# A change to a kernel

A Trainium2 kernel in Tile. Each change is traced through the code before it is run; then its result is given, and at the end why.

## The inputs

From the reference program:

~~~python
D_MODEL = 1024
BATCH = 1
SEQ = 1024
DEPTH = 1
HEAD_DIM = 64
D_MIX = D_MODEL
D_A = (3 * D_MIX) // 8
D_B = (D_MIX - D_A) // 2
D_C = D_MIX - D_A - D_B
H_A = D_A // HEAD_DIM
H_B = D_B // HEAD_DIM
H_C = D_C // HEAD_DIM
DECAY_LORA = 64
AAA_LORA = 64
N_SHIFT = 3 * D_A + DECAY_LORA + AAA_LORA
N_IN = N_SHIFT + 3 * D_B + 3 * D_C + H_C + D_MIX
BLOCK = 128
NORM_EPS = 1e-6
GN_EPS = 64e-5
kernel_name = "hybrid_rwkv7_stickbreak_fox"
_drawn_inputs = setup_inputs
def setup_inputs(seed: int = 0) -> dict:
    key = jax.random.key(seed)
    ks = jax.random.split(key, 17)
    nrm = jax.random.normal
    f32 = jnp.float32
    return {
        "x": nrm(ks[0], (BATCH, SEQ, D_MODEL), f32),
        "norm_w": 1.0 + 0.02 * nrm(ks[1], (DEPTH, D_MODEL), f32),
        "w_in": nrm(ks[2], (DEPTH, D_MODEL, N_IN), f32) * D_MODEL ** -0.5,
        "b_f": jax.random.uniform(ks[3], (DEPTH, H_C), f32, 1.0, 4.0),
        "mu": jax.random.uniform(ks[4], (DEPTH, N_SHIFT), f32),
        "w0": jax.random.uniform(ks[5], (DEPTH, D_A), f32, -6.0, 1.0),
        "w_up": 0.1 * nrm(ks[6], (DEPTH, DECAY_LORA, D_A), f32),
        "a0": 0.1 * nrm(ks[7], (DEPTH, D_A), f32),
        "a_up": 0.1 * nrm(ks[8], (DEPTH, AAA_LORA, D_A), f32),
        "k_k": 0.85 + 0.05 * nrm(ks[9], (DEPTH, D_A), f32),
        "k_a": 1.0 + 0.05 * nrm(ks[10], (DEPTH, D_A), f32),
        "r_k": 0.1 * nrm(ks[11], (DEPTH, H_A, HEAD_DIM), f32),
        "ln_x_w": 1.0 + 0.02 * nrm(ks[12], (DEPTH, D_A), f32),
        "ln_x_b": 0.02 * nrm(ks[13], (DEPTH, D_A), f32),
        "w_out": nrm(ks[14], (DEPTH, D_MIX, D_MODEL), f32) * D_MIX ** -0.5,
        "final_norm_w": 1.0 + 0.02 * nrm(ks[15], (D_MODEL,), f32),
    }
def setup_inputs(seed=0):
    import zlib
    import numpy as np
    out = dict(_drawn_inputs(seed))
    spreads = {}
    factors = {'norm_w': 3.166,
     'w_up': 4.334,
     'a0': 4.499,
     'k_k': 15.81,
     'k_a': 3.338,
     'ln_x_w': 51.194,
     'ln_x_b': 49.148,
     'final_norm_w': 8.168}
    for name, (base, spread) in spreads.items():
        noise = np.random.default_rng([zlib.crc32(name.encode()), seed]).standard_normal(out[name].shape)
        drawn = base * np.exp(spread * noise) if base else spread * noise
        out[name] = __import__('jax').numpy.asarray(drawn.astype(out[name].dtype))
    for name, factor in factors.items():
        out[name] = (out[name] * factor).astype(out[name].dtype)
    return out
~~~

## The kernel

This version passes the check below. Parts that the changes do not touch are left out, as marked.

~~~python
import math
from contextlib import ExitStack
import concourse.bass as bass
import concourse.tile as tile
from concourse import mybir
from concourse.masks import make_identity
from concourse._compat import with_exitstack
F32 = mybir.dt.float32
F32R = mybir.dt.float32r
BF16 = mybir.dt.bfloat16
I32 = mybir.dt.int32
AF = mybir.ActivationFunctionType
ALU = mybir.AluOpType
PSUM = bass.MemoryType.PSUM
DRAM = bass.MemoryType.DRAM
P = 128
S = 1024
D = 1024
KT = D // P
HD = 64
D_A, D_B, D_C = 384, 320, 320
NORM_EPS = 1e-6
GN_EPS = 64e-5
C = 64
NCH = S // C
# ... lines 26 to 29 left out
C_F, C_G = 3200, 3205
Y_TILES = [
    [(0, 128)], [(128, 128)], [(256, 128)],
    [(384, 128)], [(512, 128)], [(704, 128)], [(832, 128)],
    [(640, 64), (960, 64)],
]
# ... lines 36 to 42 stand in the diff
def pieces(cols):
    out = []
    for s, n in cols:
        if out and out[-1][0] + out[-1][1] == s:
            out[-1] = (out[-1][0], out[-1][1] + n)
        else:
            out.append((s, n))
    return out
def raw(ap):
    return ap.bitcast(F32)
@with_exitstack
def hybrid_trunk(ctx, tc, x, norm_w, w_in, b_f, mu, w0, w_up, a0, a_up, k_k, k_a,
                 r_k, ln_x_w, ln_x_b, w_out, final_norm_w, out, dbg=None):
    nc = tc.nc
    x2, out2 = x[0], out[0]
    dbg = dbg or {}
    cst = ctx.enter_context(tc.tile_pool(name="cst", bufs=1))
    hp = ctx.enter_context(tc.tile_pool(name="hp", bufs=1))
    wp = ctx.enter_context(tc.tile_pool(name="wp", bufs=2))
    yp = ctx.enter_context(tc.tile_pool(name="yp", bufs=1))
    stg = ctx.enter_context(tc.tile_pool(name="stg", bufs=2))
    dr = ctx.enter_context(tc.tile_pool(name="dr", bufs=1, space=DRAM))
    pj = ctx.enter_context(tc.tile_pool(name="pj", bufs=2, space=PSUM))
    ident = cst.tile([P, P], F32, name="ident")
    make_identity(nc, ident)
    identb = cst.tile([P, P], BF16, name="identb")
    nc.vector.tensor_copy(identb[:], ident[:])
    mtmp = cst.tile([P, P], F32, name="mtmp")
    amask = {}
    for kind, op_base in (("b", 0), ("c", 1)):
# ... lines 73 to 76 left out
        amask[kind] = cst.tile([P, P], BF16, name=f"amask_{kind}")
        nc.vector.tensor_copy(amask[kind][:], mtmp[:])
    gmask = cst.tile([P, 2 * C], F32, name="gmask")
    nc.gpsimd.memset(gmask[:], 1.0)
    for half in range(2):
        for inc in range(2):
            g = gmask[half * C:(half + 1) * C, inc * C:(inc + 1) * C]
            nc.gpsimd.affine_select(out=g, in_=g, compare_op=ALU.is_gt, fill=0.0,
                                    base=inc, pattern=[[1, C]], channel_multiplier=-1)
    smask = cst.tile([P, NCH, C + 1], F32, name="smask")
    nc.gpsimd.memset(smask[:], 1.0)
    nc.gpsimd.memset(smask[:, :, 0:1], 0.0)
    blk2 = cst.tile([P, 2], F32, name="blk2")
    blk = cst.tile([P, P], F32, name="blk")
    for t in (blk2, blk):
        nc.gpsimd.memset(t[:], 0.0)
# ... lines 93 to 98 stand in the diff
        nc.vector.tensor_scalar(t.bitcast(I32), v.bitcast(I32), 1, None, ALU.logical_shift_right)
        nc.vector.tensor_scalar(yv.bitcast(I32), t.bitcast(I32), -1.0, float(0x5F3759DF),
                                ALU.mult, ALU.add)
        for it in range(4):
            nc.vector.tensor_tensor(t, yv, yv, ALU.mult)
            nc.vector.scalar_tensor_tensor(t, t, -0.5, v, ALU.mult, ALU.mult)
            nc.vector.scalar_tensor_tensor(v if it == 3 else yv, t, 1.5, yv, ALU.add, ALU.mult)
# ... lines 106 to 108 left out
    at = 0
# ... lines 110 to 123 left out
    def col(name, j):
        return vec[:, vcol[name] + j:vcol[name] + j + 1]
    hh = [hp.tile([P, S], F32R, name=f"hh{k}") for k in range(KT)]
    hl = [hp.tile([P, S], F32R, name=f"hl{k}") for k in range(KT)]
    with tc.tile_pool(name="xs", bufs=4) as xsp, \
            tc.tile_pool(name="px", bufs=2, space=PSUM) as px:
# ... lines 130 to 132 left out
        for half in range(2):
            xn = []
            for i in range(4):
                tok = half * 4 + i
                xt = xsp.tile([P, D], F32, name="xt")
                nc.sync.dma_start(xt[:], x2[tok * P:(tok + 1) * P, :])
                junk = xsp.tile([P, D], F32, name="xjunk", bufs=1)
# ... lines 140 to 147 stand in the diff
                pt = px.tile([P, 512], F32, name="pt", tag="px")
                for i in range(4):
                    nc.tensor.transpose(pt[:, i * P:(i + 1) * P], xn[i][:, k * P:(k + 1) * P],
                                        ident[:])
                sl = slice(half * 512, half * 512 + 512)
                nc.scalar.activation(hh[k][:, sl], pt[:], AF.Copy, scale=col("norm_w", k))
                nc.vector.scalar_tensor_tensor(hl[k][:, sl], pt[:], col("norm_w", k),
                                               raw(hh[k][:, sl]), ALU.mult, ALU.subtract)
    om = cst.tile([P, 13], F32, name="om")
    nc.vector.tensor_scalar(om[:, 0:10], vec[:, vcol["mu"]:vcol["mu"] + 10], -1.0, 1.0,
                            ALU.mult, ALU.add)
    nc.vector.tensor_scalar(om[:, 10:13], vec[:, vcol["k_a"]:vcol["k_a"] + 3], -1.0, 1.0,
                            ALU.mult, ALU.add)
    wv = w_in[0].rearrange("(k p) n -> p k n", p=P)
    def load_w(src, cols):
        n = sum(c[1] for c in cols)
        wr = wp.tile([P, KT, P], F32, name="wr", tag="wr")
        at = 0
# ... lines 166 to 168 left out
        wh = wp.tile([P, KT, P], F32R, name="wh", tag="wh")
        wl = wp.tile([P, KT, P], F32R, name="wl", tag="wl")
# ... lines 171 to 173 left out
    def proj_t(cols, evac):
        n = sum(c[1] for c in cols)
        wh, wl = load_w(wv, cols)
        for half in range(2):
            sl = slice(half * 512, half * 512 + 512)
            ps = pj.tile([P, 512], F32, name="ps", tag="pj")
            for k in range(KT):
                nc.tensor.matmul(ps[:n, :], wh[:, k, :n], hh[k][:, sl], start=(k == 0), stop=False)
                nc.tensor.matmul(ps[:n, :], wh[:, k, :n], hl[k][:, sl], start=False, stop=False)
                nc.tensor.matmul(ps[:n, :], wl[:, k, :n], hh[k][:, sl], start=False,
                                 stop=(k == KT - 1))
            evac(half, ps)
# ... lines 186 to 189 left out
    cd = dr.tile([5, S], F32, name="cd")
    def split_evac(dst):
        def evac(half, ps):
            sl = slice(half * 512, half * 512 + 512)
            th = stg.tile([P, 512], F32R, name="th")
            tl = stg.tile([P, 512], F32R, name="tl")
            nc.scalar.copy(th[:], ps[:])
            nc.vector.tensor_tensor(tl[:], ps[:], raw(th[:]), ALU.subtract)
            for h in range(2):
                hs = slice(h * HD, (h + 1) * HD)
                nc.sync.dma_start(dst[h, 0, :, sl], raw(th[hs, :]))
                nc.sync.dma_start(dst[h, 1, :, sl], raw(tl[hs, :]))
        return evac
    def v_evac(dst):
        def evac(half, ps):
            tv = stg.tile([P, 512], F32, name="tv", bufs=1)
            nc.scalar.copy(tv[:], ps[:])
            pt = pj.tile([P, 512], F32, name="ptv", tag="pj")
            for i in range(4):
                nc.tensor.transpose(pt[:, i * P:(i + 1) * P], tv[:, i * P:(i + 1) * P], ident[:])
            tn = stg.tile([P, 512], F32, name="tn", bufs=1)
            nc.vector.tensor_copy(tn[:], pt[:])
            nc.sync.dma_start(dst[half * 512:half * 512 + 512].rearrange("(i p) c -> p i c", p=P),
                              tn[:].rearrange("p (i c) -> p i c", c=P))
        return evac
    cend = cst.tile([5, 1], F32, name="cend")
    def f_evac(half, ps):
        sl = slice(half * 512, half * 512 + 512)
# ... lines 218 to 224 left out
        nc.vector.tensor_tensor_scan(lf[:], lf[:], lt[:], 0.0 if half == 0 else cend[:],
                                     ALU.add, ALU.subtract)
        nc.vector.tensor_copy(cend[:], lf[:, 511:512])
        nc.vector.tensor_scalar_mul(lt[:], lf[:], -8.0)
        nc.sync.dma_start(cd[:, sl], lt[:])
    def qkv(m):
        cols = lambda w: [(head_cols(w, *hd), HD) for hd in ATT[m]]
# ... lines 232 to 239 stand in the diff
        pc = rctx.enter_context(tc.tile_pool(name="pc", bufs=2, space=PSUM))
        pm = rctx.enter_context(tc.tile_pool(name="pm", bufs=1, space=PSUM))
        def shifted(j, dst):
            m = col("mu", j)
            carry = rk.tile([P, 1], F32, name="carry", bufs=2)
            def evac(half, ps):
                o = half * 512
                nc.scalar.activation(dst[:, o:o + 512], ps[:], AF.Copy, scale=om[:, j:j + 1])
                nc.vector.scalar_tensor_tensor(dst[:, o + 1:o + 512], ps[:, 0:511], m,
                                               dst[:, o + 1:o + 512], ALU.mult, ALU.add)
                if half == 0:
                    nc.vector.tensor_scalar_mul(carry[:], ps[:, 511:512], m)
                else:
                    nc.vector.tensor_tensor(dst[:, o:o + 1], dst[:, o:o + 1], carry[:], ALU.add)
            proj_t([(j * P, P)], evac)
# ... lines 255 to 271 stand in the diff
            for half in range(2):
                sl = slice(half * 512, half * 512 + 512)
                ps = pm.tile([P, 512], F32, name="ps", tag="pm", bufs=1)
                nc.tensor.matmul(ps[:], wlora[0:64, p * P:(p + 1) * P], lo[0:64, sl],
                                 start=True, stop=True)
                nc.scalar.activation(L[:, half * 8:half * 8 + 8, 1:], c3(ps[:]), AF.Sigmoid,
                                     bias=col("w0", p))
                ps = pm.tile([P, 512], F32, name="ps", tag="pm", bufs=1)
# ... lines 280 to 286 stand in the diff
            fdec = rk.tile([P, NCH], F32, name="fdec", bufs=2)
            nc.vector.tensor_tensor(fdec[:, 0:NCH - 1], L[:, 0:NCH - 1, C], L[:, 0:NCH - 1, C // 2],
                                    ALU.subtract)
            nc.vector.tensor_tensor(fdec[:, 0:NCH - 1], fdec[:, 0:NCH - 1], L[:, 1:NCH, C // 2],
                                    ALU.add)
            Lm = rk.tile([P, NCH], F32, name="Lm")
            nc.vector.tensor_copy(Lm[:], L[:, :, C // 2])
            nc.vector.tensor_tensor(L[:], L[:], Lm[:].unsqueeze(2).to_broadcast([P, NCH, C + 1]),
                                    ALU.subtract)
            E1 = rk.tile([P, NCH, C + 1], F32, name="E1")
            nc.scalar.activation(E1[:], L[:], AF.Exp, scale=-QDEC)
# ... lines 298 to 351 stand in the diff
                ws = list(range(4 * g, min(4 * g + 4, NCH + 1)))
                ps = pm.tile([P, 512], F32, name="ps", tag="pm", bufs=1)
                for i, w in enumerate(ws):
                    nc.tensor.transpose(ps[:, i * P:(i + 1) * P], xv[:, w * C:w * C + P], ident[:])
                pv4 = ps[:].rearrange("p (w c) -> p w c", c=P)
                ev = [w for w in ws if w < NCH]
# ... lines 358 to 371 left out
            GA = rk.tile([P, NCH, 2, C], F32, name="GA")
            GR = rk.tile([P, NCH, 2, C], F32, name="GR")
            for g in range(NCH // 4):
                for h in range(2):
                    hs = slice(h * HD, (h + 1) * HD)
                    ps = pg.tile([P, 512], F32, name="ps", tag="pg")
# ... lines 378 to 384 left out
                    for i, G in enumerate((GA, GR)):
                        nc.vector.tensor_tensor(
                            G[:, 4 * g:4 * g + 4, h, :], p4[:, :, i, :],
                            gmask[:, i * C:(i + 1) * C].unsqueeze(1).to_broadcast([P, 4, C]),
                            ALU.mult)
            BKn = BK[:].rearrange("p c a t -> p c (a t)")
            for g in range(NCH // 4):
                ps = pm.tile([P, 512], F32, name="ps", tag="pm", bufs=1)
                for i in range(4):
# ... lines 394 to 410 stand in the diff
                n = H32 - 1 - s
                tmp = LT2[:, 0:s, 0:n]
                nc.vector.tensor_tensor(tmp, LT[:, 0:s, s:s + 1].to_broadcast([64, s, n]),
                                        LT[:, s:s + 1, s + 1:].to_broadcast([64, s, n]), ALU.mult)
                nc.vector.tensor_tensor(LT[:, 0:s, s + 1:], LT[:, 0:s, s + 1:], tmp, ALU.add)
# ... lines 416 to 430 stand in the diff
                    r0 = h * HD
                    nc.tensor.matmul(q1[r0 + H32:r0 + C, c, :], GA[r0:r0 + H32, c, h, H32:],
                                     T1[r0:r0 + H32, c, :], start=True, stop=True)
            for h in range(2):
                r0 = h * HD + H32
                nc.scalar.copy(T1[r0:r0 + H32], q1[r0:r0 + H32])
            q2 = pg.tile([P, NCH, H32], F32, name="q2", tag="pg")
            for c in range(NCH):
# ... lines 439 to 461 stand in the diff
                else:
                    px_ = pc.tile([P, C], F32, name="px_", tag="pc")
                    for h in range(2):
                        hs = slice(h * HD, (h + 1) * HD)
                        nc.tensor.matmul(px_[hs, :], AR[hs, c, 0, :], st[hs, :], start=True, stop=True)
                    Xt = rk.tile([P, C], F32, name="Xt", bufs=2)
                    nc.vector.tensor_tensor(Xt[:], px_[:], Z[:, c, :], ALU.add)
                    X = Xt[:]
# ... lines 470 to 476 stand in the diff
                    pst = pc.tile([P, C], F32, name="pst", tag="pc")
                    for h in range(2):
                        hs = slice(h * HD, (h + 1) * HD)
                        nc.tensor.matmul(pst[hs, :], BKn[:, c, hs], UV[:, c, h, :],
                                         start=True, stop=True)
                    sn = rk.tile([P, C], F32, name="sn", bufs=3)
# ... lines 483 to 489 left out
                for h in range(2):
                    hs = slice(h * HD, (h + 1) * HD)
                    if c > 0:
                        nc.tensor.matmul(yt[hs, c % 8, :], st[hs, :], AR[hs, c, 1, :],
                                         start=True, stop=False)
                    nc.tensor.matmul(yt[hs, c % 8, :], UV[:, c, h, :], GR[:, c, h, :],
                                     start=(c == 0), stop=True)
                if c < NCH - 1:
# ... lines 498 to 517 stand in the diff
        pz = actx.enter_context(tc.tile_pool(name="pz", bufs=3, space=PSUM))
# ... lines 519 to 529 stand in the diff
            for z in range(2):
                zs = slice(z * HD, (z + 1) * HD)
                nc.sync.dma_start(raw(KS[zs]), kd[m][:, z].rearrange("h c t -> c h t"))
            for hl_ in range(2):
                for z in range(2):
                    zs = slice(z * HD, (z + 1) * HD)
                    nc.sync.dma_start(raw(QS[zs, :, hl_, :]), qd[m][:, hl_].rearrange("h c t -> c h t"))
            nc.sync.dma_start(VS[:], vd[m][:].rearrange("(j p) c -> p j c", p=P))
# ... lines 538 to 657 stand in the diff
def kernel(**inputs):
    import numpy as _np
    import concourse.bacc as _bacc
    import concourse.tile as _tile
# ... lines 662 to 665 left out
    for name in _INS:
        a = _np.ascontiguousarray(inputs[name])
        arrays[f"in_{name}_dram"] = a
        args.append(nc.dram_tensor(f"in_{name}_dram", a.shape, _mybir.dt.from_np(a.dtype),
                                   kind="ExternalInput").ap())
    for i, (shape, dtype) in enumerate(_OUTS):
        dt = _mybir.dt.from_np(_np.dtype(dtype))
        args.append(nc.dram_tensor(f"out_{i}_dram", shape, dt, kind="ExternalOutput").ap())
# ... lines 674 to 678 left out
~~~

## The check

Each version is built for the chip and then run in the instruction-level simulator with its race detector on. The run must end, and the outputs must be finite and agree with the reference within bounds. A version can fail by a data race, a semaphore race, a deadlock, NaN or inf, wrong values, a read of memory that it has not written, or a refusal by the build. The simulator fills memory that was never written with NaN and refuses most reads of bytes that still belong to an earlier tile. Tile gives a tile its slot at its first write; tiles of one tag take their slots in the order in which the code first writes them, while other ready work may be reordered; a deadlock over slots is found when the kernel is built.

## Change 1, to the kernel above

~~~diff
--- before.py
+++ after.py
@@ -36,7 +36,7 @@
 ATT = {3: (("b", 0), ("b", 1)), 4: (("b", 2), ("b", 3)),
        5: (("c", 0), ("c", 1)), 6: (("c", 2), ("c", 3)),
        7: (("b", 4), ("c", 4))}
-ATT_ORDER = [3, 5, 4, 6, 7]
+ATT_ORDER = [3, 4, 7, 5, 6]
 def head_cols(which, kind, h):
     base = {"q": (C_QB, C_QC), "k": (C_KB, C_KC), "v": (C_VB, C_VC)}[which]
     return (base[0] if kind == "b" else base[1]) + h * HD
@@ -93,6 +93,8 @@
     for h in range(2):
         nc.gpsimd.memset(blk2[h * HD:(h + 1) * HD, h:h + 1], 1.0)
         nc.gpsimd.memset(blk[h * HD:(h + 1) * HD, h * HD:(h + 1) * HD], 1.0)
+    epsc = cst.tile([P, 1], F32, name="epsc")
+    nc.gpsimd.memset(epsc[:], NORM_EPS)
     nsc = cst.tile([P, 3, 16], F32, name="nsc")
     def rsqrt(v, n, scr=None):
         yv, t = nsc[:, 0, :n], nsc[:, 1, :n]
@@ -140,8 +142,8 @@
                 ss = xsp.tile([P, 1], F32, name="xss")
                 nc.scalar.activation(junk[:], xt[:], AF.Square, accum_out=ss[:])
                 rs = xsp.tile([P, 1], F32, name="xrs")
-                nc.vector.tensor_scalar(rs[:], ss[:], 1.0 / D, NORM_EPS, ALU.mult, ALU.add)
-                rsqrt(rs[:], 1)
+                nc.scalar.activation(rs[:], ss[:], AF.Sqrt, bias=epsc[:], scale=1.0 / D)
+                nc.vector.reciprocal(rs[:], rs[:])
                 nc.vector.tensor_scalar_mul(xt[:], xt[:], rs[:])
                 xn.append(xt)
             for k in range(KT):
@@ -232,8 +234,19 @@
         proj_t(cols("q"), split_evac(qd[m]))
         proj_t(cols("k"), split_evac(kd[m]))
         proj_t(cols("v"), v_evac(vd[m]))
-    fillers = [lambda: qkv(ATT_ORDER[0]), lambda: proj_t([(C_F, 5)], f_evac)]
-    fillers += [lambda m=m: qkv(m) for m in ATT_ORDER[1:]]
+    def silu_evac(m):
+        def evac(half, ps):
+            sl = slice(half * 512, half * 512 + 512)
+            sg = stg.tile([P, 512], F32, name="sg", tag="tv", bufs=1)
+            nc.scalar.activation(sg[:], ps[:], AF.Sigmoid)
+            if m < 3:
+                nc.gpsimd.tensor_tensor(y[m][:, sl], y[m][:, sl], sg[:], ALU.mult)
+                nc.vector.tensor_tensor(y[m][:, sl], ps[:], y[m][:, sl], ALU.mult)
+            else:
+                nc.vector.tensor_tensor(y[m][:, sl], ps[:], sg[:], ALU.mult)
+        return evac
+    def gate(m):
+        proj_t([(C_G + s, n) for s, n in Y_TILES[m]], silu_evac(m))
     with ExitStack() as rctx:
         rk = rctx.enter_context(tc.tile_pool(name="rk", bufs=1))
         pg = rctx.enter_context(tc.tile_pool(name="pg", bufs=2, space=PSUM))
@@ -255,17 +268,42 @@
         lo = rk.tile([P, S], F32, name="lo")
         shifted(9, lo[:])
         nc.scalar.activation(lo[0:64, :], lo[0:64, :], AF.Tanh)
-        for p in range(3):
+        flat = lambda t: t[:].rearrange("p c t -> p (c t)")[:, 0:S]
+        c3 = lambda ap: ap.rearrange("p (c t) -> p c t", t=C)
+        def head_rsqrt(src, dst, op0, s0, op1, s1):
+            ps = pm.tile([P, 512], F32, name="ps", tag="pm", bufs=1)
+            for j in range(KT):
+                nc.tensor.matmul(ps[:, j:16:8], src[:, j * P:(j + 1) * P], blk2[:],
+                                 start=True, stop=True)
+            hv = rk.tile([P, 16], F32, name="hv", bufs=2)
+            nc.vector.tensor_scalar(hv[:], ps[:, 0:16], s0, s1, op0, op1)
+            rsqrt(hv[:], 16)
+            ps = pm.tile([P, 512], F32, name="ps", tag="pm", bufs=1)
+            nc.tensor.transpose(ps[0:16, 0:P], hv[:], ident[:])
+            ht = rk.tile([16, P], F32, name="ht", bufs=1)
+            nc.vector.tensor_copy(ht[:], ps[0:16, 0:P])
+            nc.sync.dma_start(dst[:], ht[:])
+        def head_bcast(dst, src):
+            for h in range(2):
+                nc.sync.dma_start(
+                    dst[h * HD:(h + 1) * HD],
+                    src[h * 8:h * 8 + 8].rearrange("j p -> (j p)").unsqueeze(0)
+                    .to_broadcast([HD, S]))
+        def rwkv_pair(p):
             big = lambda name, **kw: rk.tile([P, S], F32, name=name, **kw)
             xr, xk = big("xr"), big("xk")
             xv = rk.tile([P, C + S + C], F32, name="xv")
             nc.gpsimd.memset(xv[:, 0:C], 0.0)
             nc.gpsimd.memset(xv[:, C + S:], 0.0)
             v_ = xv[:, C:C + S]
-            shifted(p, xr[:])
             shifted(3 + p, xk[:])
-            shifted(6 + p, v_)
-            c3 = lambda ap: ap.rearrange("p (c t) -> p c t", t=C)
+            sq = big("sq")
+            nc.scalar.activation(sq[:], xk[:], AF.Square, scale=col("k_k", p))
+            n2d = dr.tile([16, P], F32, name=f"n2d{p}")
+            head_rsqrt(sq, n2d, ALU.max, 1e-24, ALU.mult, 1.0)
+            kn = inv = sq
+            head_bcast(inv[:], n2d)
+            nc.vector.scalar_tensor_tensor(kn[:], xk[:], col("k_k", p), inv[:], ALU.mult, ALU.mult)
             L = rk.tile([P, NCH, C + 1], F32, name="L")
             nc.gpsimd.memset(L[:, :, 0:1], 0.0)
             A = big("A")
@@ -280,7 +318,6 @@
                 nc.tensor.matmul(ps[:], wlora[64:128, p * P:(p + 1) * P], lo[64:128, sl],
                                  start=True, stop=True)
                 nc.scalar.activation(A[:, sl], ps[:], AF.Sigmoid, bias=col("a0", p))
-            flat = lambda t: t[:].rearrange("p c t -> p (c t)")[:, 0:S]
             Lf = L[:].rearrange("p c t -> p (c t)")
             nc.vector.tensor_tensor_scan(Lf, smask[:].rearrange("p c t -> p (c t)"), Lf, 0.0,
                                          ALU.mult, ALU.add)
@@ -298,54 +335,34 @@
             nc.scalar.activation(L[:], L[:], AF.Exp, scale=QDEC)
             E2 = L
             nc.scalar.activation(fdec[:, 0:NCH - 1], fdec[:, 0:NCH - 1], AF.Exp, scale=-QDEC)
-            sq = big("sq")
-            nc.scalar.activation(sq[:], xk[:], AF.Square, scale=col("k_k", p))
-            n2d = dr.tile([16, P], F32, name=f"n2d{p}")
-            def head_rsqrt(src, dst, op0, s0, op1, s1):
-                ps = pm.tile([P, 512], F32, name="ps", tag="pm", bufs=1)
-                for j in range(KT):
-                    nc.tensor.matmul(ps[:, j:16:8], src[:, j * P:(j + 1) * P], blk2[:],
-                                     start=True, stop=True)
-                hv = rk.tile([P, 16], F32, name="hv", bufs=2)
-                nc.vector.tensor_scalar(hv[:], ps[:, 0:16], s0, s1, op0, op1)
-                rsqrt(hv[:], 16)
-                ps = pm.tile([P, 512], F32, name="ps", tag="pm", bufs=1)
-                nc.tensor.transpose(ps[0:16, 0:P], hv[:], ident[:])
-                ht = rk.tile([16, P], F32, name="ht", bufs=2)
-                nc.vector.tensor_copy(ht[:], ps[0:16, 0:P])
-                nc.sync.dma_start(dst[:], ht[:])
-            def head_bcast(dst, src):
-                for h in range(2):
-                    nc.sync.dma_start(
-                        dst[h * HD:(h + 1) * HD],
-                        src[h * 8:h * 8 + 8].rearrange("j p -> (j p)").unsqueeze(0)
-                        .to_broadcast([HD, S]))
-            head_rsqrt(sq, n2d, ALU.max, 1e-24, ALU.mult, 1.0)
-            inv = sq
-            head_bcast(inv[:], n2d)
+            shifted(p, xr[:])
+            shifted(6 + p, v_)
+            k2 = xk
+            ka = A
+            t2 = big("t2")
+            nc.vector.tensor_scalar(t2[:], A[:], col("k_a", p), om[:, 10 + p:11 + p],
+                                    ALU.mult, ALU.add)
+            nc.vector.tensor_tensor(ka[:], kn[:], A[:], ALU.mult)
+            nc.vector.tensor_tensor(k2[:], xk[:], t2[:], ALU.mult)
+            rkk = t2
+            nc.gpsimd.tensor_tensor(rkk[:], k2[:], xr[:], ALU.mult)
             AR = rk.tile([P, NCH, 2, C], F32, name="AR")
             BK = rk.tile([P, NCH, 2, C], F32, name="BK")
             kn = sq
-            nc.vector.scalar_tensor_tensor(kn[:], xk[:], col("k_k", p), inv[:], ALU.mult, ALU.mult)
             nc.vector.scalar_tensor_tensor(AR[:, :, 0, :], c3(kn[:]), -1.0, E1[:, :, 0:C],
                                            ALU.mult, ALU.mult)
             nc.vector.tensor_tensor(AR[:, :, 1, :], c3(xr[:]), E1[:, :, 1:], ALU.mult)
-            nc.vector.tensor_tensor(kn[:], kn[:], A[:], ALU.mult)
-            nc.vector.tensor_scalar(A[:], A[:], col("k_a", p), om[:, 10 + p:11 + p],
-                                    ALU.mult, ALU.add)
-            nc.vector.tensor_tensor(xk[:], xk[:], A[:], ALU.mult)
             for h in range(2):
                 hs = slice(h * HD, (h + 1) * HD)
-                nc.vector.tensor_tensor(BK[hs, :, h, :], c3(kn[:])[hs], E2[hs, :, 1:], ALU.mult)
-                nc.vector.tensor_tensor(BK[hs, :, 1 - h, :], c3(xk[:])[hs], E2[hs, :, 1:], ALU.mult)
-            nc.gpsimd.tensor_tensor(xk[:], xk[:], xr[:], ALU.mult)
+                nc.vector.tensor_tensor(BK[hs, :, h, :], c3(ka[:])[hs], E2[hs, :, 1:], ALU.mult)
+                nc.vector.tensor_tensor(BK[hs, :, 1 - h, :], c3(k2[:])[hs], E2[hs, :, 1:], ALU.mult)
             rkb = rk.tile([P, P], F32, name="rkb")
             nc.vector.tensor_scalar_mul(rkb[:], blk[:], col("r_k", p))
             BV = y[p]
             for half in range(2):
                 sl = slice(half * 512, half * 512 + 512)
                 ps = pm.tile([P, 512], F32, name="ps", tag="pm", bufs=1)
-                nc.tensor.matmul(ps[:], rkb[:], xk[:, sl], start=True, stop=True)
+                nc.tensor.matmul(ps[:], rkb[:], rkk[:, sl], start=True, stop=True)
                 nc.vector.tensor_tensor(BV[:, sl], ps[:], v_[:, sl], ALU.mult)
             UV = rk.tile([P, NCH, 2, C], F32, name="UV")
             for g in range(5):
@@ -394,17 +411,29 @@
                     nc.tensor.transpose(ps[:, i * P:(i + 1) * P],
                                         BK[:, 4 * g + i].rearrange("p a t -> p (a t)"), ident[:])
                 nc.scalar.copy(BKn[:, 4 * g:4 * g + 4, :].rearrange("p c k -> p (c k)"), ps[:])
+            Z = rk.tile([P, NCH, C], F32, name="Z")
+            for g in range(2):
+                ps = pg.tile([P, 8, C], F32, name="ps", tag="pg")
+                for i in range(8):
+                    c = 8 * g + i
+                    for h in range(2):
+                        ks = slice(64, 128) if h == 0 else slice(0, 64)
+                        nc.tensor.matmul(ps[h * HD:(h + 1) * HD, i, :], GA[ks, c, h, :],
+                                         UV[ks, c, h, :], start=True, stop=True)
+                nc.scalar.copy(Z[:, 8 * g:8 * g + 8, :], ps[:])
             H32 = C // 2
             dTi = dr.tile([2, 2, NCH, H32, H32], F32, name=f"dTi{p}")
             dTo = dr.tile([2, 2, NCH, H32, H32], F32, name=f"dTo{p}")
             dTt = dr.tile([2, NCH, H32, H32], F32, name=f"dTt{p}")
-            sq32 = lambda t: flat(t)[0:64].rearrange("p (j t) -> p j t", t=H32)
-            LT, LT2 = sq32(E1), sq32(L)
-            for b in range(2):
-                for h in range(2):
-                    r0 = h * HD + b * H32
-                    nc.sync.dma_start(dTi[b, h].rearrange("c j t -> j c t"),
-                                      GA[r0:r0 + H32, :, h, b * H32:(b + 1) * H32])
+            LT = flat(E1)[0:64].rearrange("p (j t) -> p j t", t=H32)
+            LT2 = flat(L)[0:64].rearrange("p (j t) -> p j t", t=H32)
+            for g in range(2):
+                gs = slice(8 * g, 8 * g + 8)
+                for b in range(2):
+                    for h in range(2):
+                        r0 = h * HD + b * H32
+                        nc.sync.dma_start(dTi[b, h, gs].rearrange("c j t -> j c t"),
+                                          GA[r0:r0 + H32, gs, h, b * H32:(b + 1) * H32])
             nc.sync.dma_start(LT, dTi[:].rearrange("b h c j t -> (b h c) j t"))
             nc.vector.memset(flat(E1)[0:64, 0:H32 * H32:H32 + 1], 1.0)
             for s in range(1, H32 - 1):
@@ -416,15 +445,13 @@
             nc.sync.dma_start(dTo[:].rearrange("b h c j t -> (b h c) j t"), LT)
             nc.scalar.copy(LT2[0:32].rearrange("p t j -> p j t"), LT[0:32])
             nc.sync.dma_start(dTt[:].rearrange("h c t j -> (h c) t j"), LT2[0:32])
-            R = sq[:].rearrange("p (c t) -> p c t", t=C)
-            nc.gpsimd.memset(sq[:], 0.0)
             T1 = A[:, 0:NCH * H32].rearrange("p (c t) -> p c t", t=H32)
             for h in range(2):
-                for b in range(2):
+                nc.sync.dma_start(T1[h * HD:h * HD + H32], dTt[h].rearrange("c t j -> t c j"))
+                for b in (1, 0):
                     r0 = h * HD + b * H32
-                    nc.sync.dma_start(R[r0:r0 + H32, :, b * H32:(b + 1) * H32],
+                    nc.sync.dma_start(GA[r0:r0 + H32, :, h, b * H32:(b + 1) * H32],
                                       dTo[b, h].rearrange("c j t -> j c t"))
-                nc.sync.dma_start(T1[h * HD:h * HD + H32], dTt[h].rearrange("c t j -> t c j"))
             q1 = pg.tile([P, NCH, H32], F32, name="q1", tag="pg")
             for c in range(NCH):
                 for h in range(2):
@@ -439,23 +466,14 @@
                 for h in range(2):
                     r0 = h * HD
                     nc.tensor.matmul(q2[r0:r0 + H32, c, :], T1[r0 + H32:r0 + C, c, :],
-                                     R[r0 + H32:r0 + C, c, H32:], start=True, stop=True)
+                                     GA[r0 + H32:r0 + C, c, h, H32:], start=True, stop=True)
             for h in range(2):
                 r0 = h * HD
-                nc.scalar.copy(R[r0:r0 + H32, :, H32:], q2[r0:r0 + H32])
-            Z = c3(flat(L))
-            for g in range(2):
-                ps = pg.tile([P, 8, C], F32, name="ps", tag="pg")
-                for i in range(8):
-                    c = 8 * g + i
-                    for h in range(2):
-                        ks = slice(64, 128) if h == 0 else slice(0, 64)
-                        nc.tensor.matmul(ps[h * HD:(h + 1) * HD, i, :], GA[ks, c, h, :],
-                                         UV[ks, c, h, :], start=True, stop=True)
-                nc.scalar.copy(Z[:, 8 * g:8 * g + 8, :], ps[:])
+                nc.scalar.copy(GA[r0:r0 + H32, :, h, H32:], q2[r0:r0 + H32])
             st = None
             yt = None
-            Y = GA[:].rearrange("p c h t -> p (c h t)")[:, 0:S]
+            Y = big("Y")[:]
+            Y2 = Z[:].rearrange("p c t -> p (c t)")
             for c in range(NCH):
                 if c == 0:
                     X = Z[:, 0, :]
@@ -470,7 +488,7 @@
                 pu = pc.tile([P, C], F32, name="pu", tag="pc")
                 for h in range(2):
                     hs = slice(h * HD, (h + 1) * HD)
-                    nc.tensor.matmul(pu[hs, :], R[hs, c, :], X[hs], start=True, stop=True)
+                    nc.tensor.matmul(pu[hs, :], GA[hs, c, h, :], X[hs], start=True, stop=True)
                 nc.vector.tensor_copy(UV[0:64, c, 0, :], pu[0:64, :])
                 nc.scalar.copy(UV[64:128, c, 1, :], pu[64:128, :])
                 if c < NCH - 1:
@@ -498,20 +516,27 @@
                     st = sn
                     if c < NCH - 2:
                         fst = rk.tile([P, C], F32, name="fst", bufs=2)
-                        nc.gpsimd.tensor_scalar_mul(fst[:], sn[:], fdec[:, c + 1:c + 2])
+                        nc.vector.tensor_scalar_mul(fst[:], sn[:], fdec[:, c + 1:c + 2])
                 if c % 8 == 7:
                     sl = slice((c - 7) * C, (c + 1) * C)
                     yf = yt[:].rearrange("p c t -> p (c t)")
                     nc.scalar.copy(Y[:, sl], yf)
-                    nc.scalar.activation(A[:, sl], yf, AF.Square)
+                    nc.scalar.activation(Y2[:, sl], yf, AF.Square)
             gvd = dr.tile([16, P], F32, name=f"gvd{p}")
-            head_rsqrt(A, gvd, ALU.mult, 1.0 / HD, ALU.add, GN_EPS)
-            GI = flat(E1)
+            head_rsqrt(Y2, gvd, ALU.mult, 1.0 / HD, ALU.add, GN_EPS)
+            GI = UV[:].rearrange("p c h t -> p (c h t)")[:, 0:S]
             head_bcast(GI, gvd)
             nc.vector.scalar_tensor_tensor(Y, Y, col("ln_w", p), GI, ALU.mult, ALU.mult)
             nc.vector.scalar_tensor_tensor(y[p][:], Y, col("ln_b", p), BV[:], ALU.add, ALU.add)
-            for _ in range(2):
-                fillers.pop(0)()
+        rwkv_pair(0)
+        qkv(ATT_ORDER[0])
+        rwkv_pair(1)
+        qkv(ATT_ORDER[1])
+        gate(0)
+        rwkv_pair(2)
+        qkv(ATT_ORDER[2])
+        gate(1)
+        proj_t([(C_F, 5)], f_evac)
     with ExitStack() as actx:
         yp2 = actx.enter_context(tc.tile_pool(name="yp2", bufs=1))
         ap_ = actx.enter_context(tc.tile_pool(name="att", bufs=1))
@@ -519,11 +544,8 @@
         pt_ = actx.enter_context(tc.tile_pool(name="ptr", bufs=2, space=PSUM))
         pv = actx.enter_context(tc.tile_pool(name="pv", bufs=1, space=PSUM))
         y += [yp2.tile([P, S], F32, name=f"y{m}") for m in range(3, 8)]
-        G_ = [ap_.tile([P, S + 1], F32, name=f"G{i}") for i in range(2)]
-        for g in G_:
-            nc.vector.memset(g[:, S:S + 1], 1.0)
-        turn = 0
-        for m in ATT_ORDER:
+        turn = [0]
+        def load_tile(m):
             QS = ap_.tile([P, 2, 2, S], F32R, name="QS")
             KS = ap_.tile([P, 2, S], F32R, name="KS")
             VS = ap_.tile([P, KT, P], F32, name="VS", bufs=2)
@@ -538,120 +560,154 @@
             cb = {}
             for h, (kind, n) in enumerate(ATT[m]):
                 if kind == "c":
-                    cb[h] = ap_.tile([P, S], F32, name="cb", bufs=2)
-                    nc.sync.dma_start(cb[h][:], cd[n:n + 1, :].to_broadcast([P, S]))
+                    cb[h] = ap_.tile([P, S + 1], F32, name="cb", tag="G", bufs=2)
+                    nc.sync.dma_start(cb[h][:, 0:S], cd[n:n + 1, :].to_broadcast([P, S]))
+            return QS, KS, VS, cb
+        def weights(m, h, i, ld):
+            QS, KS, VS, cb = ld
+            kind, n = ATT[m][h]
+            nk = (i + 1) * P
+            wide = [(s, min(512, nk - s)) for s in range(0, nk, 512)]
+            zt = []
+            qs = slice(i * P, (i + 1) * P)
+            for s, w in wide:
+                z = pz.tile([P, 512], F32, name="z", tag="z")
+                last = s + w == nk
+                nc.tensor.matmul(z[:, :w], QS[:, h, 0, qs], KS[:, h, s:s + w],
+                                 start=True, stop=False)
+                nc.tensor.matmul(z[:, :w], QS[:, h, 1, qs], KS[:, h, s:s + w],
+                                 start=False, stop=not last)
+                if last:
+                    nc.tensor.matmul(z[:, w - P:w], identb[:], amask[kind][:],
+                                     start=False, stop=True)
+                zt.append(z)
+            W = ap_.tile([P, S], F32, name="W", bufs=3)
+            if kind == "b":
+                g = ap_.tile([P, S + 1], F32, name="g", tag="G", bufs=2)
+                o = S - nk
+                nc.gpsimd.memset(g[:, S:S + 1], 1.0)
+                for (s, w), z in zip(wide, zt):
+                    nc.scalar.activation(g[:, o + s:o + s + w], z[:, :w], AF.Sigmoid, scale=-0.125)
+                    nc.scalar.activation(W[:, s:s + w], z[:, :w], AF.Sigmoid, scale=0.125)
+                gr = g[:, o:S][:, ::-1]
+                nc.vector.tensor_tensor_scan(gr, gr, gr, 1.0, ALU.mult, ALU.bypass)
+                nc.vector.tensor_tensor(W[:, :nk], W[:, :nk], g[:, o + 1:S + 1], ALU.mult)
+            else:
+                mx = ap_.tile([P, 2], F32, name="mx", bufs=4)
+                for a, ((s, w), z) in enumerate(zip(wide, zt)):
+                    nc.vector.tensor_tensor_reduce(W[:, s:s + w], z[:, :w], cb[h][:, s:s + w],
+                                                   0.125, -3.0e38, ALU.add, ALU.max,
+                                                   mx[:, a:a + 1])
+                nm = ap_.tile([P, 1], F32, name="nm", bufs=4)
+                if len(wide) == 2:
+                    nc.vector.tensor_scalar(nm[:], mx[:, 0:1], mx[:, 1:2], -1.0, ALU.max, ALU.mult)
+                else:
+                    nc.vector.tensor_scalar_mul(nm[:], mx[:, 0:1], -1.0)
+                sm = ap_.tile([P, 1], F32, name="sm", bufs=4)
+                nc.scalar.activation(W[:, :nk], W[:, :nk], AF.Exp, bias=nm[:], accum_out=sm[:])
+                nc.vector.reciprocal(sm[:], sm[:])
+                nc.vector.tensor_scalar_mul(W[:, :nk], W[:, :nk], sm[:])
+            AT = ap_.tile([P, S], F32, name="AT", bufs=2)
+            for s, w in wide:
+                pt = pt_.tile([P, 512], F32, name="pt", tag="pt")
+                for j in range(w // P):
+                    nc.tensor.transpose(pt[:, j * P:(j + 1) * P],
+                                        W[:, s + j * P:s + (j + 1) * P], ident[:])
+                if kind == "c" or turn[0] % 4 == 3:
+                    nc.scalar.copy(AT[:, s:s + w], pt[:, :w])
+                else:
+                    nc.scalar.copy(AT[:, s:s + w], pt[:, :w])
+                turn[0] += 1
+            return AT
+        def attend(m, heads, ld):
+            VS = ld[2]
+            ys = slice(heads[0] * HD, (heads[-1] + 1) * HD)
             for i in range(8):
-                nk = (i + 1) * P
                 if i % 4 == 0:
                     av = pv.tile([P, 512], F32, name="av")
-                for h, (kind, n) in enumerate(ATT[m]):
-                    wide = [(s, min(512, nk - s)) for s in range(0, nk, 512)]
-                    zt = []
-                    qs = slice(i * P, (i + 1) * P)
-                    for s, w in wide:
-                        z = pz.tile([P, 512], F32, name="z", tag="z")
-                        last = s + w == nk
-                        nc.tensor.matmul(z[:, :w], QS[:, h, 0, qs], KS[:, h, s:s + w],
-                                         start=True, stop=False)
-                        nc.tensor.matmul(z[:, :w], QS[:, h, 1, qs], KS[:, h, s:s + w],
-                                         start=False, stop=not last)
-                        if last:
-                            nc.tensor.matmul(z[:, w - P:w], identb[:], amask[kind][:],
-                                             start=False, stop=True)
-                        zt.append(z)
-                    W = ap_.tile([P, S], F32, name="W", bufs=2)
-                    if kind == "b":
-                        g = G_[turn % 2]
-                        turn += 1
-                        o = S - nk
-                        for (s, w), z in zip(wide, zt):
-                            nc.scalar.activation(g[:, o + s:o + s + w], z[:, :w], AF.Sigmoid, scale=-0.125)
-                            nc.scalar.activation(W[:, s:s + w], z[:, :w], AF.Sigmoid, scale=0.125)
-                        gr = g[:, o:S][:, ::-1]
-                        nc.vector.tensor_tensor_scan(gr, gr, gr, 1.0, ALU.mult, ALU.bypass)
-                        nc.vector.tensor_tensor(W[:, :nk], W[:, :nk], g[:, o + 1:S + 1], ALU.mult)
-                    else:
-                        mx = ap_.tile([P, 2], F32, name="mx", bufs=4)
-                        for a, ((s, w), z) in enumerate(zip(wide, zt)):
-                            nc.vector.tensor_tensor_reduce(W[:, s:s + w], z[:, :w], cb[h][:, s:s + w],
-                                                           0.125, -3.0e38, ALU.add, ALU.max,
-                                                           mx[:, a:a + 1])
-                        nm = ap_.tile([P, 1], F32, name="nm", bufs=4)
-                        if len(wide) == 2:
-                            nc.vector.tensor_scalar(nm[:], mx[:, 0:1], mx[:, 1:2], -1.0, ALU.max, ALU.mult)
-                        else:
-                            nc.vector.tensor_scalar_mul(nm[:], mx[:, 0:1], -1.0)
-                        sm = ap_.tile([P, 1], F32, name="sm", bufs=4)
-                        nc.scalar.activation(W[:, :nk], W[:, :nk], AF.Exp, bias=nm[:], accum_out=sm[:])
-                        nc.vector.reciprocal(sm[:], sm[:])
-                        nc.gpsimd.tensor_scalar_mul(W[:, :nk], W[:, :nk], sm[:])
-                    AT = ap_.tile([P, S], F32, name="AT", bufs=2)
-                    for s, w in wide:
-                        pt = pt_.tile([P, 512], F32, name="pt", tag="pt")
-                        for j in range(w // P):
-                            nc.tensor.transpose(pt[:, j * P:(j + 1) * P],
-                                                W[:, s + j * P:s + (j + 1) * P], ident[:])
-                        if h == 0:
-                            nc.scalar.copy(AT[:, s:s + w], pt[:, :w])
-                        else:
-                            nc.vector.tensor_copy(AT[:, s:s + w], pt[:, :w])
-                    hs = slice(h * HD, (h + 1) * HD)
-                    for j in range(i + 1):
+                ats = [weights(m, h, i, ld) for h in heads]
+                for j in range(i + 1):
+                    for h, AT in zip(heads, ats):
+                        hs = slice(h * HD, (h + 1) * HD)
                         nc.tensor.matmul(av[hs, (i % 4) * P:(i % 4 + 1) * P], VS[:, j, hs],
                                          AT[:, j * P:(j + 1) * P], start=(j == 0), stop=(j == i))
                 if i % 4 == 3:
                     sl = slice((i - 3) * P, (i + 1) * P)
-                    nc.vector.tensor_copy(y[m][:, sl], av[:])
-    for m in range(8):
-        def g_evac(half, ps, m=m):
-            sl = slice(half * 512, half * 512 + 512)
-            sg = stg.tile([P, 512], F32, name="sg", tag="tv", bufs=1)
-            nc.scalar.activation(sg[:], ps[:], AF.Sigmoid)
-            nc.gpsimd.tensor_tensor(y[m][:, sl], y[m][:, sl], sg[:], ALU.mult)
-            nc.vector.tensor_tensor(y[m][:, sl], ps[:], y[m][:, sl], ALU.mult)
-        proj_t([(C_G + s, n) for s, n in Y_TILES[m]], g_evac)
-    yh, yl = hh, hl
-    for m in range(8):
-        nc.scalar.copy(yh[m][:], y[m][:])
-        nc.vector.tensor_tensor(yl[m][:], y[m][:], raw(yh[m][:]), ALU.subtract)
+                    nc.vector.tensor_tensor(y[m][ys, sl], av[ys], y[m][ys, sl], ALU.mult)
+        gate(3)
+        ld = load_tile(3)
+        attend(3, [0, 1], ld)
+        gate(4)
+        ld = load_tile(4)
+        attend(4, [0, 1], ld)
+        gate(7)
+        gate(5)
+        gate(6)
+        gate(2)
+        ld = load_tile(7)
+        attend(7, [0], ld)
+        qkv(5)
+        attend(7, [1], ld)
+        ld = load_tile(5)
+        attend(5, [0, 1], ld)
+        qkv(6)
+        ld = load_tile(6)
+        attend(6, [0, 1], ld)
     with ExitStack() as octx:
-        op = octx.enter_context(tc.tile_pool(name="op", bufs=2))
+        op = octx.enter_context(tc.tile_pool(name="op", bufs=1))
         po = octx.enter_context(tc.tile_pool(name="po", bufs=3, space=PSUM))
         NQ = 256
-        res = op.tile([P, 8, D], F32, name="res", bufs=1)
         fn = op.tile([P, D], F32, name="fn", bufs=1)
-        nc.sync.dma_start(fn[:], final_norm_w.unsqueeze(0).to_broadcast([P, D]))
+        nc.scalar.dma_start(fn[:], final_norm_w.unsqueeze(0).to_broadcast([P, D]))
+        yh = [op.tile([P, S], F32R, name=f"yh{m}") for m in range(8)]
+        yl = [op.tile([P, S], F32R, name=f"yl{m}") for m in range(8)]
+        for m in range(8):
+            nc.scalar.copy(yh[m][:], y[m][:])
+            nc.vector.tensor_tensor(yl[m][:], y[m][:], raw(yh[m][:]), ALU.subtract)
+        wq = []
+        for q in range(D // NQ):
+            if q == 0:
+                tiles = [op.tile([P, S], F32R, name=f"o{i}") for i in range(4)]
+            else:
+                tiles = [(hh if i < 2 else hl)[2 * q + i % 2] for i in range(4)]
+            for part in range(2):
+                wr = wp.tile([P, 4, NQ], F32, name="wro", tag="wr")
+                for mm in range(4):
+                    at = 0
+                    for s, n in Y_TILES[4 * part + mm]:
+                        nc.sync.dma_start(wr[at:at + n, mm, :], w_out[0][s:s + n, q * NQ:(q + 1) * NQ])
+                        at += n
+                fw = wr[:].rearrange("p m n -> p (m n)")
+                nc.scalar.copy(tiles[part][:], fw)
+                nc.gpsimd.tensor_tensor(tiles[2 + part][:], fw, raw(tiles[part][:]), ALU.subtract)
+            wq.append(tiles)
+        ss = op.tile([P, 8, 4], F32, name="ss")
+        rs = op.tile([P, 8], F32, name="rs")
+        res = [op.tile([P, D], F32, name="res", bufs=8) for i in range(8)] if False else y
         for i in range(8):
-            nc.sync.dma_start(res[:, i, :], x2[i * P:(i + 1) * P, :])
+            nc.scalar.dma_start(res[i][:], x2[i * P:(i + 1) * P, :])
         for q in range(D // NQ):
-            wr = op.tile([P, 8, NQ], F32, name="or", bufs=1)
-            for m in range(8):
-                at = 0
-                for s, n in Y_TILES[m]:
-                    nc.sync.dma_start(wr[at:at + n, m, :], w_out[0][s:s + n, q * NQ:(q + 1) * NQ])
-                    at += n
-            wh = op.tile([P, 8, NQ], F32R, name="oh")
-            wl = op.tile([P, 8, NQ], F32R, name="ol")
-            nc.scalar.copy(wh[:], wr[:])
-            nc.gpsimd.tensor_tensor(wl[:], wr[:], raw(wh[:]), ALU.subtract)
+            tiles = wq[q]
             for i in range(8):
                 ts_ = slice(i * P, (i + 1) * P)
                 ps = po.tile([P, NQ], F32, name="ps")
                 for m in range(8):
-                    nc.tensor.matmul(ps[:], yh[m][:, ts_], wh[:, m, :], start=(m == 0), stop=False)
-                    nc.tensor.matmul(ps[:], yh[m][:, ts_], wl[:, m, :], start=False, stop=False)
-                    nc.tensor.matmul(ps[:], yl[m][:, ts_], wh[:, m, :], start=False, stop=(m == 7))
+                    ms = slice((m % 4) * NQ, (m % 4 + 1) * NQ)
+                    wh, wl = tiles[m // 4], tiles[2 + m // 4]
+                    nc.tensor.matmul(ps[:], yh[m][:, ts_], wh[:, ms], start=(m == 0), stop=False)
+                    nc.tensor.matmul(ps[:], yh[m][:, ts_], wl[:, ms], start=False, stop=False)
+                    nc.tensor.matmul(ps[:], yl[m][:, ts_], wh[:, ms], start=False, stop=(m == 7))
                 qs = slice(q * NQ, (q + 1) * NQ)
-                nc.vector.tensor_tensor(res[:, i, qs], ps[:], res[:, i, qs], ALU.add)
-        for i in range(8):
-            junk = op.tile([P, D], BF16, name="ojunk", bufs=1)
-            ss = op.tile([P, 1], F32, name="oss")
-            nc.scalar.activation(junk[:], res[:, i, :], AF.Square, accum_out=ss[:])
-            rs = op.tile([P, 1], F32, name="ors")
-            nc.vector.tensor_scalar(rs[:], ss[:], 1.0 / D, NORM_EPS, ALU.mult, ALU.add)
-            rsqrt(rs[:], 1)
-            nc.vector.scalar_tensor_tensor(res[:, i, :], res[:, i, :], rs[:], fn[:], ALU.mult, ALU.mult)
-            nc.sync.dma_start(out2[i * P:(i + 1) * P, :], res[:, i, :])
+                nc.vector.tensor_tensor(res[i][:, qs], ps[:], res[i][:, qs], ALU.add)
+                junk = op.tile([P, NQ], BF16, name="ojunk", bufs=2)
+                nc.scalar.activation(junk[:], res[i][:, qs], AF.Square, accum_out=ss[:, i, q:q + 1])
+                if q == 3:
+                    r1 = rs[:, i:i + 1]
+                    nc.vector.tensor_reduce(r1, ss[:, i, :], axis=mybir.AxisListType.X, op=ALU.add)
+                    nc.scalar.activation(r1, r1, AF.Sqrt, bias=epsc[:], scale=1.0 / D)
+                    nc.vector.reciprocal(r1, r1)
+                    nc.vector.scalar_tensor_tensor(res[i][:], res[i][:], r1, fn[:], ALU.mult, ALU.mult)
+                    nc.sync.dma_start(out2[i * P:(i + 1) * P, :], res[i][:])
 _INS = ["x", "norm_w", "w_in", "b_f", "mu", "w0", "w_up", "a0", "a_up", "k_k", "k_a", "r_k",
         "ln_x_w", "ln_x_b", "w_out", "final_norm_w"]
 _OUTS = [((1, 1024, 1024), "float32")]
~~~

### Trace

1. Hunks in order.
- `ATT_ORDER` becomes `[3, 4, 7, 5, 6]`; `epsc` [P,1] is added to `cst`.
- The input norm uses a Sqrt activation plus reciprocal on `xrs`.
- `fillers` is replaced by `silu_evac` and `gate`, with `sg` under tag `tv`, bufs 1.
- The RWKV loop becomes `rwkv_pair(p)`. It adds `t2`, `Z` and `Y`, keeps `ka` in `A`, and runs `head_rsqrt` earlier.
- `R` is replaced by in-place `GA`; `GI` moves onto `UV`, and `Y2` onto `Z`.
- qkv, gate and f projections are interleaved with the pairs.
- Attention is split into `load_tile`, `weights` and `attend`. `cb` and `g` share tag `G` (2 slots), `W` has 3, and the gate is multiplied at evacuation.
- The output stage puts `yh`, `yl` and `o0..o3` in `op`, reuses `hh`/`hl` for weights, and sets `res` to `y`.

2. Norm. `epsc` is memset before any use, and the bias is a [128,1] operand as ScalarE takes it. The result is 1/sqrt(ss/D + eps). Closed.

3. `kn`, `ka`, `k2`. `kn = inv = sq` is written by `head_bcast(inv[:], n2d)` and then scaled. `A` is filled by both sigmoid halves before `t2` reads it. `ka` overwrites `A` only after `t2` was computed from it, and `k2` overwrites `xk` after `kn` was formed. `AR` reads unmodified `kn`, as before. `rkk` is k2·xr in `t2`, and its GpSimd operands are all SBUF. The values match the old code.

4. Does `GA` hold what `R` held? `R` had zeros in rows 32..63, columns 0..31 of each head. In `GA` that block is zero because `gmask` with base 0 keeps only t > p. The diagonal blocks come from `dTo`, and the upper block from `q2`. `q1` reads the old upper block first; `q2` reads the block that `b=1` wrote back. `Z` now reads the other-head rows of `GA` and `UV` earlier, before any `UV[0:64, c, 0, :]` write. The write-back touches only head h's own rows. Closed, as Tile tracks these accesses.

5. `Y` has its own buffer, and `Y2` overwrites `Z` columns (c-7)*64..(c+1)*64 after chunk c has consumed them. At c=7 it covers chunks 0..7, all read by then; at c=15, chunks 8..15. `GI` overwrites `UV` after the last state matmul. Closed.

6. Space in `rk`: eight 4096-byte tiles (`xr, xk, sq, A, t2, Z, Y, lo`) make 32768; five of 8192 make 40960; `xv`, `L` and `E1` make 12928; `rkb` is 512; the small tiles are about 2600. That is about 89800 bytes. Parts of `cst` and of `f_evac`'s staging are left out, so the full total cannot be formed, and no verdict rests on it.

7. Tag `G` with a mixed tile: `load_tile(7)` writes one `cb`, held until `attend(7, [1], ld)`. `attend(7, [0], ld)` then writes eight `g` tiles, one per i. Is there a slot cycle? One slot stays with `cb`. Each `g` is released after its product into `W`, so a free slot always returns. Tile 5 takes both slots for its two `cb`s after tile 7 has finished, and no `g` is needed there. Two `AT`s are held per i and freed by the `av` matmuls. PSUM is pj 2 + pz 3 + pt 2 + pv 1 = 8 banks. Closed.

8. Gating in attention. `gate(3)` writes `y[3]` whole, then `attend` multiplies `av[ys]` into it. The same holds for 4, 7, 5 and 6. `gate(0)`, `gate(1)` and `gate(2)` follow their pairs. `f_evac` writes `cd` before `load_tile(7)` reads it. `attend(7, [0])` evacuates only partitions 0..63. The algebra holds.

9. Output stage: which memory is `y`? `y += [yp2.tile([P, S], F32, name=f"y{m}") for m in range(3, 8)]`, where `yp2` was entered on `actx`. `with ExitStack() as octx:` opens after `actx` has closed. So y[3..7], 5*4096 = 20480 bytes, belong to a closed pool. In the old code all late uses of `y` preceded the first use of `op` in program order: `yh, yl = hh, hl` copied them out first. Now `op` tiles are written while `y` is still needed: the `fn` DMA comes first, `yh`/`yl` are copied from `y`, and then `res = y` keeps y[3..7] alive to the last output DMA.

10. Could `op` lie clear of `yp2`? `op`: `fn` 4096, `yh` 32768, `yl` 32768, `o0..o3` 16384, `ss` 128, `rs` 32, `ojunk` 1024, about 87200. Still open beneath: `hp` 16*4096 = 65536; `wp` 3*2*4096 = 24576; `yp`, with y[0..2], 12288; `stg` at least 4096+4096+2048+2048 = 12288; `cst` at least `smask` 4160, three [P,128] fp32 at 1536, `gmask` 512, and the bf16 tiles 768, about 7000. The sum without `yp2` is about 208900 bytes; with it, about 229400. The Trainium skill's SBUF page gives about 208 KiB usable, 212992 bytes. Disjoint placement misses by some 16 KiB, so `op` must take bytes that `yp2` held.

11. What does the overlap do? A tile's release depends on all its accessors, so y[3..7] are released only after their last ones. Those include `nc.vector.scalar_tensor_tensor(res[i][:], res[i][:], r1, fn[:], ...)` and `nc.sync.dma_start(out2[i * P:(i + 1) * P, :], res[i][:])` for i = 3..7. An `op` tile on those bytes cannot be first written before that release. Yet the final line reads `fn`, and `res[i]` is added from `ps`, whose matmuls read every `yh`, `yl` and `o` tile. Every large `op` tile is therefore upstream of the release of `y`, whichever of them lands on the bytes. With `fn` at the start: `fn` waits for y3, and y3's last use waits for `fn`. That is a cycle over slots.

12. Alternative: if the release took no account of accesses traced after the pool closed, `fn` or `yh` would overwrite y[3..7], and `nc.scalar.copy(yh[m][:], y[m][:])` would then read another tile's bytes. That is also a failure, of another class. The stated release rule, with releases generated after the accesses are recorded, favours the cycle.

13. Remaining: `hh[2q + i % 2]` gives indices 2..7 for q = 1..3, each used once and written after the last projection. The `wro` tile is 4*256*4 = 4096 bytes under tag `wr`, the same size. `o` tile columns `(m % 4) * NQ` match the packing by `part`. These hold.

14. Weighing: the recurrence, gating and attention edits close. The certain fault is keeping y[3..7] live through `op`, which must occupy their bytes. The forecast is a slot deadlock found at build, with a read of another tile's data as the lesser alternative.

Verdict before the run: it deadlocks (chance of passing: 9 in 100).

### Result

The version was refused by the build.

~~~text
ValueError: Not enough space for pool "rk" with 87.8125 kb per partition, max_allocated=0 in MemoryType.SB. There was 86.5 kb per partition left
  Pool allocated at kernel.py:251
  line 731, in kernel: hybrid_trunk(tc, *args)
~~~

## Trying a fix

The message refuses pool "rk": 87.8125 kb wanted, 86.5 kb left, so 1.3125 kb too much. Step 6 listed these tiles but gave no verdict. The change sets it off with `Y = big("Y")[:]`, 4 kb, beside new `t2` and `Z`. `t2` is last read by the `rkb` matmuls, before `Y` is written, so `Y` can stand on it; shrinking another tile would disturb live data. The refusal hides steps 9 to 11: `res` keeps y[3..7] in use after `actx` closes, under `op`. `yp2` must outlive `actx`. Of 88576 bytes, y[3..7] then leave 68096 for 87200 of `op`. Unused `hh[0]`, `hh[1]`, `hl[0]`, `hl[1]` can replace `o0` to `o3`, and an idle `wh` slot can hold `fn`, leaving 66720.

~~~diff
--- before.py
+++ after.py
@@ -473,5 +473,5 @@
             st = None
             yt = None
-            Y = big("Y")[:]
+            Y = t2[:]
             Y2 = Z[:].rearrange("p c t -> p (c t)")
             for c in range(NCH):
@@ -539,5 +539,5 @@
         proj_t([(C_F, 5)], f_evac)
     with ExitStack() as actx:
-        yp2 = actx.enter_context(tc.tile_pool(name="yp2", bufs=1))
+        yp2 = ctx.enter_context(tc.tile_pool(name="yp2", bufs=1))
         ap_ = actx.enter_context(tc.tile_pool(name="att", bufs=1))
         pz = actx.enter_context(tc.tile_pool(name="pz", bufs=3, space=PSUM))
@@ -658,5 +658,5 @@
         po = octx.enter_context(tc.tile_pool(name="po", bufs=3, space=PSUM))
         NQ = 256
-        fn = op.tile([P, D], F32, name="fn", bufs=1)
+        fn = wp.tile([P, D], F32, name="fn", tag="wh")
         nc.scalar.dma_start(fn[:], final_norm_w.unsqueeze(0).to_broadcast([P, D]))
         yh = [op.tile([P, S], F32R, name=f"yh{m}") for m in range(8)]
@@ -667,8 +667,5 @@
         wq = []
         for q in range(D // NQ):
-            if q == 0:
-                tiles = [op.tile([P, S], F32R, name=f"o{i}") for i in range(4)]
-            else:
-                tiles = [(hh if i < 2 else hl)[2 * q + i % 2] for i in range(4)]
+            tiles = [(hh if i < 2 else hl)[2 * q + i % 2] for i in range(4)]
             for part in range(2):
                 wr = wp.tile([P, 4, NQ], F32, name="wro", tag="wr")
~~~

Pool `rk` falls to 83.8125 kb. `att` needs about 61 kb beside 20 kb of `yp2`. `op` with `yp2` comes to 87200 of 88576 bytes, a margin of 1376. No `op` tile then lies on y[3..7], so the cycle of step 11 is gone. The next pair's `t2` waits for the last use of `Y`, which precedes it in the code. Risks are the narrow margin and faults in the large change that the refusal hid. Chance of passing: 77 in 100.

The patched version passed the check.

The run confirms that the patched version fits and passes; it was not run on a chip. The patch cures the space fault for the check. It gives up `Y`'s own tile, so the next pair's `t2` waits for `Y`'s last use. The hunks for `yp2`, `fn` and `o0` to `o3` had no run of their own and are not proven needed. "shrinking another tile would disturb live data" is too strong: `xr` is also last read before `Y` is written.

## Why change 1 failed

The rule, from the message, is that a pool must fit whole beside the pools still open. Before the change `Z` was a view of `L`, `Y` a view of `GA`, and `t2` did not exist. Three tiles of 4096 bytes came in and `ht` gave back 512, a net growth of 11776 bytes, so the old `rk` fitted.

The second fault was read from the code and shown by no run. Its rule is that, by default, the tiles of a pool on the bytes of a released pool wait for all of that pool's users, the last use included. An `op` tile on the bytes of `y[3..7]` would wait for a use that itself needs that tile; which tile lands there is not printed.

On a chip. The build refuses this version, so no program exists and nothing reaches a chip.

The trace in hindsight. Step 6 visited the right pool and stopped: "the full total cannot be formed". Its estimate for `rk` was only about 120 bytes under the true 89920. Step 10 then listed what stays open: `hp` 65536, `wp` 24576, `yp` 12288, `stg` at least 12288, `cst` at least about 7000, together about 121700. Added to 89800 that is about 211500, within 1.5 KB of the 212992 bytes that step 10 used as the limit, with `vec`, `om`, `nsc` and `epsc` not yet counted. The printed tiles alone could not prove the refusal, but they left almost no room for the parts left out. The false step was to let no verdict rest on that sum.

Steps 9 to 11 named a second fault, `y[3..7]` used after `yp2` closes. No run reached it unpatched, and the patched version passed with it mended, so whether it deadlocks was not tested. Step 14's forecast of a slot deadlock was wrong for this version, because the build stopped at `rk`, before those pools.

To carry over. When a change adds tiles to a pool, or turns reused views into tiles of their own, add the pool to everything open beside it in bytes, printed staging tiles included, before tracing any later pool.
